# A change to a kernel

A Trainium2 kernel in raw Bass. Each change is traced through the code before it is run; then its result is given, and at the end why.

## The inputs

From the reference program:

~~~python
D_MODEL = 2048
BATCH = 1
SEQ = 256
DEPTH = 2
DEC_BATCH = 8
DEC_SEQ = 8
PAST_LEN = 2048
PAGE_SIZE = 128
N_A_LAYERS = DEPTH // 2
N_B_LAYERS = DEPTH - N_A_LAYERS
CONV_A_WIDTH = 31
FFN_CONV_WIDTH = 3
D_FF = ((8 * D_MODEL // 3 + 255) // 256) * 256
HEAD_DIM = 64
N_HEADS = D_MODEL // HEAD_DIM
N_KV_HEADS = max(1, N_HEADS // 8)
GROUP = N_HEADS // N_KV_HEADS
WINDOW = 128
BLOCK = WINDOW
DN_ALPHA = (2.0 * DEPTH) ** 0.25
DN_BETA = (8.0 * DEPTH) ** -0.25
LN_EPS = 1e-5
NEG_BIG = -1e30
kernel_name = 'yoco_conformer_swa_sink_decoder_step'
_drawn_inputs = setup_inputs
def setup_inputs(seed: int = 0) -> dict:
    key = jax.random.key(seed)
    ks = jax.random.split(key, 32)
    nrm = lambda k, shape, scale: jax.random.normal(k, shape, dtype=jnp.float32) * scale
    D, F, KVW = D_MODEL, D_FF, N_KV_HEADS * HEAD_DIM
    return {
        'x_prompt': nrm(ks[0], (BATCH, SEQ, D), 1.0),
        'x_sample': nrm(ks[1], (DEC_BATCH, DEC_SEQ, D), 1.0),
        'state_conv_a': nrm(ks[2], (N_A_LAYERS, DEC_BATCH, CONV_A_WIDTH - 1, D), 0.5),
        'state_ffn_conv': nrm(ks[3], (DEPTH, DEC_BATCH, FFN_CONV_WIDTH - 1, F), 1.0),
        'cache_k_win': nrm(ks[4], (DEC_BATCH, WINDOW, N_KV_HEADS, HEAD_DIM), 1.0),
        'cache_v_win': nrm(ks[5], (DEC_BATCH, WINDOW, N_KV_HEADS, HEAD_DIM), 1.0),
        'a_w_in': nrm(ks[6], (N_A_LAYERS, D, 2 * D), D ** -0.5),
        'a_b_in': nrm(ks[7], (N_A_LAYERS, 2 * D), 0.02),
        'a_w_dw': nrm(ks[8], (N_A_LAYERS, CONV_A_WIDTH, D), CONV_A_WIDTH ** -0.5),
        'a_b_dw': nrm(ks[9], (N_A_LAYERS, D), 0.02),
        'a_norm_g': 1.0 + nrm(ks[10], (N_A_LAYERS, D), 0.02),
        'a_norm_b': nrm(ks[11], (N_A_LAYERS, D), 0.02),
        'a_w_out': nrm(ks[12], (N_A_LAYERS, D, D), D ** -0.5 * DN_BETA),
        'a_b_out': nrm(ks[13], (N_A_LAYERS, D), 0.02),
        'w_kv': nrm(ks[14], (D, 2 * KVW), D ** -0.5),
        'b_w_q': nrm(ks[15], (N_B_LAYERS, D, N_HEADS * HEAD_DIM), D ** -0.5),
        'b_sinks': nrm(ks[16], (N_B_LAYERS, N_HEADS), 0.5),
        'b_w_o': nrm(ks[17], (N_B_LAYERS, N_HEADS * HEAD_DIM, D), (N_HEADS * HEAD_DIM) ** -0.5 * DN_BETA),
        'f_w_up': nrm(ks[18], (DEPTH, D, 2 * F), D ** -0.5),
        'f_w_dw': nrm(ks[19], (DEPTH, FFN_CONV_WIDTH, F), FFN_CONV_WIDTH ** -0.5),
        'f_b_dw': nrm(ks[20], (DEPTH, F), 0.02),
        'f_w_down': nrm(ks[21], (DEPTH, F, D), F ** -0.5 * DN_BETA),
        'ln_mix_g': 1.0 + nrm(ks[22], (DEPTH, D), 0.02),
        'ln_mix_b': nrm(ks[23], (DEPTH, D), 0.02),
        'ln_ffn_g': 1.0 + nrm(ks[24], (DEPTH, D), 0.02),
        'ln_ffn_b': nrm(ks[25], (DEPTH, D), 0.02),
    }
def setup_inputs(seed=0):
    import zlib
    import numpy as np
    out = dict(_drawn_inputs(seed))
    spreads = {}
    factors = {'a_b_dw': 5.772,
     'a_norm_g': 8.0,
     'a_norm_b': 8.0,
     'a_b_out': 3.623,
     'b_sinks': 4.59,
     'f_b_dw': 8.0}
    for name, (base, spread) in spreads.items():
        noise = np.random.default_rng([zlib.crc32(name.encode()), seed]).standard_normal(out[name].shape)
        drawn = base * np.exp(spread * noise) if base else spread * noise
        out[name] = __import__('jax').numpy.asarray(drawn.astype(out[name].dtype))
    for name, factor in factors.items():
        out[name] = (out[name] * factor).astype(out[name].dtype)
    return out
~~~

## The kernel

This version passes the check below. Parts that the changes do not touch are left out, as marked.

~~~python
from contextlib import ExitStack, nullcontext
from collections import namedtuple
import numpy as np
import concourse.bass as bass
from concourse import mybir
F32 = mybir.dt.float32
F32R = mybir.dt.float32r
ALU = mybir.AluOpType
ACT = mybir.ActivationFunctionType
AXX = mybir.AxisListType.X
P = 128
D = 2048
KD = D // P
SEQ = 256
NB, NQ = 8, 8
NS = NB * NQ
T = SEQ + NS
# ... lines 18 to 20 left out
LAYERS = 2
CW = 31
HIST = CW - 1
FW = 3
SEG = 8
NSEG = T // SEG
PSEG = SEQ // SEG
SEGW = HIST + SEG
HD = 64
NH = 32
WINDOW = 128
SKEYS = WINDOW + NQ
ALPHA = float((2.0 * LAYERS) ** 0.25)
EPS = 1e-5
QSCALE = float(HD ** -0.5)
BATCHES = [(0, 1), (1, 2), (2, 4), (4, 8), (8, 12), (12, 16)]
NBT = len(BATCHES)
POOL_TAPS = 12
# ... lines 39 to 41 left out
TX = T + 2
# ... lines 43 to 46 left out
GQ = KD // 2
UNITS = 2
# ... lines 49 to 68 left out
def columns(table):
    at, out = 0, {}
# ... lines 71 to 75 left out
def trunk_kernel(nc, io):
# ... lines 77 to 79 left out
    with ExitStack() as ctx:
        def sb(name, shape, dt=F32):
            return ctx.enter_context(nc.sbuf_tensor(name, shape, dt))
        def sem(name):
            return ctx.enter_context(nc.semaphore(name))
        def bank(name):
            return ctx.enter_context(nc.psum_tensor(name, [P, 512], F32))
        xr = sb("xr", [P, KD, T])
        xhx = sb("xh", [P, KD, TX], F32R)
        xlx = sb("xl", [P, KD, TX], F32R)
# ... lines 90 to 98 left out
        acc_sum, acc_sq, shift, rstd = (rows4[:, i, :] for i in range(4))
        probs_t = rows4[:, :, :].rearrange("p a b -> p (a b)")[:, 0:6 * P]
        ffn_in = sb("ffn_in", [P, KF, NB, FW - 1])
        ffn_out = sb("ffn_out", [P, KF, NB + 1, FW - 1])
        gate_s = sb("gate_s", [P, NB, FW - 1 + NQ])
        with nc.sbuf_tensor("conv_y", [P, KD, T], F32) as conv_y, \
                nc.sbuf_tensor("u_pad", [P, HIST + T], F32) as u_pad, \
                nc.sbuf_tensor("u_seg", [P, NSEG, SEGW], F32) as u_seg, \
                nc.sbuf_tensor("hist", [P, KD, NB, HIST], F32) as hist, \
                nc.sbuf_tensor("prods", [P, POOL_TAPS, T], F32) as prods:
            pass
        with nc.sbuf_tensor("k_t", [P, 2, T], F32) as k_t, \
# ... lines 111 to 122 stand in the diff
                nc.sbuf_tensor("ux", [P, 2, KD, TX], F32R) as ux:
            pass
        h_split = sb("h_split", [P, HALF, 2, T], F32R)
        hh, hl = h_split[:, :, 0, :], h_split[:, :, 1, :]
        uxh, uxl = ux[:, 0, :, :], ux[:, 1, :, :]
        unscaled = {1: (uxh, uxl, "mix", 0), 2: (xhx, xlx, "ffn", 0), 3: (uxh, uxl, "mix", 1)}
        acc = [bank("acc0"), bank("acc1")]
        sc = [bank("sc0"), bank("sc1")]
        pt = [bank("pt0"), bank("pt1")]
        ot = bank("ot")
        st = bank("st")
        def par(name):
            a, n, shape = pcols[name]
            return params[:, a:a + n].rearrange("p (i t) -> p i t", t=shape[1])
        def const(name):
            a, n, shape = ccols[name]
            v = consts[:, a:a + n]
            return v.rearrange("p (i t) -> p i t", t=shape[1]) if len(shape) == 2 else v
        ident, ones_mean, ones_tile = const("ident"), const("ones_mean"), const("ones_tile")
        v_t = work[:, :, :]
        probs_s = [ffn_out[:, :, :, :].rearrange("p a b c -> p (a b c)")[:, b * UNITS * SKEYS:(b + 1) * UNITS * SKEYS]
                   .rearrange("p (u k) -> p u k", u=UNITS) for b in range(2)]
        work_flat = work[:, :, :].rearrange("p a b -> p (a b)")
        s_probs_t, s_probs_tn = work_flat[:, 0:UNITS * P], work_flat[:, UNITS * P:2 * UNITS * P]
        s_negmax, s_rowsum, s_sinkexp = smx[:, 1, 4:6], smx[:, 2, 4:6], smx[:, 3, 4:6]
        s_denom, s_rdenom = smx[:, 4, 4:6], smx[:, 5, 4:6]
        rowmax, negmax = smx[:, 0, :], smx[:, 1, 0:4]
        rowsum, sinkexp = smx[:, 2, 0:4], smx[:, 3, 0:4]
        denom, rdenom = smx[:, 4, 0:4], smx[:, 5, 0:4]
        raw_loaded = [sem(f"raw_loaded{s}") for s in range(4)]
        hi_ready, lo_ready = sem("hi_ready"), sem("lo_ready")
        multiplied = sem("multiplied")
        bank_read = [sem("bank_read0"), sem("bank_read1")]
        x_loaded = [sem(f"x_loaded{b}") for b in range(NBT)]
        tables_loaded = sem("tables_loaded")
        rhs_hi_ready, rhs_ready = sem("rhs_hi_ready"), sem("rhs_ready")
        zero_ready = sem("zero_ready")
        hist_loaded, state_saved, useg_built = sem("hist_loaded"), sem("state_saved"), sem("useg_built")
        prod_ready, parts_joined = sem("prod_ready"), sem("parts_joined")
        products_summed, sum_taken = sem("products_summed"), sem("sum_taken")
        dve_taps, pool_taps, conv0_done = sem("dve_taps"), sem("pool_taps"), sem("conv0_done")
        shift_ready, shift_taken, shifted = sem("shift_ready"), sem("shift_taken"), sem("shifted")
        squared, square_added = sem("squared"), sem("square_added")
        sum_added, sq_added = sem("sum_added"), sem("sq_added")
        mean_taken = sem("mean_taken")
        mean_ready, mean_squared, moments_ready = sem("mean_ready"), sem("mean_squared"), sem("moments_ready")
        var_ready, std_ready, rstd_ready = sem("var_ready"), sem("std_ready"), sem("rstd_ready")
        centered, scaled, applied = sem("centered"), sem("scaled"), sem("applied")
        ffn_in_loaded, ffn_out_saved = sem("ffn_in_loaded"), sem("ffn_out_saved")
        gate_taken, taps_done, gelu_done = sem("gate_taken"), sem("taps_done"), sem("gelu_done")
        h_hi_ready, h_ready = sem("h_hi_ready"), sem("h_ready")
# ... lines 174 to 179 stand in the diff
        s_scores_ready, s_scores_read, s_step = sem("s_scores_ready"), sem("s_scores_read"), sem("s_step")
        s_exp_done, s_turned, s_taken = sem("s_exp_done"), sem("s_turned"), sem("s_taken")
        s_out_ready, s_out_read = sem("s_out_ready"), sem("s_out_read")
        att_hi_ready, att_ready = sem("att_hi_ready"), sem("att_ready")
        last_applied, y_saved = sem("last_applied"), sem("y_saved")
        ux_hi_ready, ux_ready, rows_ready = sem("ux_hi_ready"), sem("ux_ready"), sem("rows_ready")
        fix_step, gate_fixed = sem("fix_step"), sem("gate_fixed")
        mid_fix, mid_scaled, mid_shifted, mid_applied = (sem(f"mid_{n}") for n in ("fix", "scaled", "shifted", "applied"))
        late_scaled, late_shifted = sem("late_scaled"), sem("late_shifted")
        late_applied, late_hi_ready, late_ready = sem("late_applied"), sem("late_hi_ready"), sem("late_ready")
        def chunk(p, ip, par_, j):
            return 2 * p.base + 4 * ip + 2 * par_ + j
        def splits(p, ip, par_, j):
            if p.base == 0 and isinstance(ip, int) and ip == 0:
                return 2 * j + par_ + 1
            return chunk(p, ip, par_, j) + 1
        def group_done(p, ip, par_):
            return chunk(p, ip, par_, 0) + 2
        def bank_count(p, ip):
            return p.base // 2 + ip + 1
        RHS_X, RHS_CONV = 0, NBT
        ATT = [(slice(0, 2), slice(0, SEQ)), (slice(2, GQ), slice(0, SEQ)), (slice(0, GQ), slice(SEQ, T)),
               (slice(GQ, KD), slice(0, T))]
        def s_bank(h):
            return sc[0] if h > ROUNDS // 2 and h % 2 else st
# ... lines 205 to 216 left out
        after = {a.name: b for a, b in zip(order, order[1:])}
        block = ctx.enter_context(nc.Block())
        @block.sync
        def _(sp):
            def load(p, ip, par_, wait=True, chunks=(0, 1)):
                for j in chunks:
                    slot, n = 2 * par_ + j, p.kt * P
                    if wait:
                        sp.wait_ge(lo_ready, splits(p, ip - 1, par_, j) if p.base == 0 and isinstance(ip, int)
# ... lines 226 to 262 left out
        def _(pool):
# ... lines 264 to 272 left out
            pool.dma_start(io["kc_out"], io["k_cache"][:, NQ:WINDOW, :]).then_inc(kv_saved, 16)
            pool.dma_start(io["vc_out"], io["v_cache"][:, NQ:WINDOW, :]).then_inc(kv_saved, 16)
# ... lines 275 to 279 left out
            pool.wait_ge(multiplied, 2 * ph["w_kv"].base)
# ... lines 281 to 283 left out
            pool.dma_start(v_c[:, :, :], io["v_cache"].rearrange("n k c -> k n c")).then_inc(cache_loaded, 16)
            pool.wait_ge(bank_read[0], bank_count(ph["w_kv"], 1))
            pool.wait_ge(bank_read[1], bank_count(ph["w_kv"], 1))
# ... lines 287 to 294 left out
        def _(pe):
            def project_chunk(p, ip, par_, j, hi, lo, rhs_wait=None, width=T):
                slot = 2 * par_ + j
                if j == 0 and not (p.base == 0 and isinstance(ip, int) and ip == 0):
                    pe.wait_ge(bank_read[par_], bank_count(p, ip) - 1)
                pe.wait_ge(lo_ready, splits(p, ip, par_, j))
                for i in range(p.kt):
# ... lines 302 to 309 left out
                    mm = pe.matmul(out, wl, hi[:, k, 0:width], start=False, stop=last)
                mm.then_inc(multiplied, 1)
# ... lines 312 to 314 left out
            def project_first_pair(p, hi, lo, event):
                for par_ in range(2):
                    if p.base:
                        pe.wait_ge(bank_read[par_], bank_count(p, 0) - 1)
                for b, (first, end) in enumerate(BATCHES):
                    pe.wait_ge(rhs_ready, event + b + 1)
                    for par_ in range(2):
                        for k in range(first, end):
# ... lines 323 to 330 left out
                            mm = pe.matmul(out, wl, hi[:, k, :], start=False, stop=(k == KD - 1))
# ... lines 332 to 368 left out
            def finish_moments(p, n):
                pe.wait_ge(bank_read[1], bank_count(p, p.groups // 2 - 1))
# ... lines 371 to 374 left out
            def add_moments(i, between=None):
                first, last = isinstance(i, int) and i == 0, isinstance(i, int) and i == KD - 1
                pe.wait_ge(shifted, i + 1)
                mm = pe.matmul(st[:, 0:T], ones_mean, conv_y[:, i, :], start=first, stop=last)
                if last:
                    mm.then_inc(mean_ready, 1)
# ... lines 381 to 407 left out
            def ffn(l, before):
                for h in range(2):
                    up, down = ph[f"up{l}{h}"], ph[f"down{l}{h}"]
                    if h == 0:
                        project_chunk(up, 0, 0, 0, uxh, uxl, rhs_wait=(ux_ready, KD * 2 * l), width=TX)
                        finish_moments(before, 2 * l + 1)
                        project_chunk(up, 0, 0, 1, uxh, uxl, rhs_wait=(ux_ready, KD * 2 * l), width=TX)
# ... lines 415 to 426 left out
            project_chunk(p, 0, 0, 0, xhx, xlx, rhs_wait=(ux_ready, KD), width=TX)
            finish_moments(ph["down01"], 2)
            project_chunk(p, 0, 0, 1, xhx, xlx, rhs_wait=(ux_ready, KD), width=TX)
# ... lines 430 to 433 left out
            def turn_v():
                pe.wait_ge(bank_read[0], bank_count(ph["w_kv"], 1))
                pe.wait_ge(bank_read[1], bank_count(ph["w_kv"], 1))
# ... lines 437 to 441 left out
                for m in range(NB // UNITS):
                    dst, at = [pt[1], ot][m // 2], (m % 2) * 256
# ... lines 444 to 457 left out
            def turn_probs(pair, par_, first=False):
# ... lines 459 to 461 left out
                pe.wait_ge(softmax_step, 10 * t + 10)
# ... lines 463 to 466 left out
            def weigh_values(pair, par_, a, first=False):
# ... lines 468 to 476 left out
                for r in range(2):
                    mm = pe.matmul(ot[rows[r], P:2 * P], v_p[:, 1, head[r]], probs_t[:, (3 * r + 2) * P:(3 * r + 3) * P],
                                   start=False, stop=True)
                mm.then_inc(out_ready, 1)
            def sample_scores(h):
                a, batch = s_units(h)
                bank = s_bank(h)
                if h % (ROUNDS // 2) == 0:
                    for par_ in range(2):
                        pe.wait_ge(bank_read[par_], bank_count(ph["w_q"], (a + 1) * KD // 4 - 1))
                if h == 0:
                    pe.wait_ge(cache_loaded, 48)
                    pe.wait_ge(new_keys_placed, UNITS)
                if h == GQ // 2 + 1:
                    pe.wait_ge(scores_read, 2 * KD)
                elif h:
                    pe.wait_ge(s_out_read, UNITS * (h if h <= GQ // 2 else h - 1))
                for u, n in enumerate(batch):
                    for half in range(2):
                        rows = slice(HD * half, HD * half + HD)
                        q = q_s[rows, a, n, :, :].rearrange("p g q -> p (g q)")
                        mm = pe.matmul(bank[rows, u * SKEYS:(u + 1) * SKEYS], q, kc_t[rows, a, n, :],
                                       start=True, stop=True)
                mm.then_inc(s_scores_ready, 1)
            def sample_turn(h):
                bank = s_bank(h)
                pe.wait_ge(s_step, 6 * h + 6)
                for u in range(UNITS):
                    pe.transpose(bank[:, u * P:(u + 1) * P], probs_s[h % 2][:, u, cached(u)], ident)
                both = probs_s[h % 2].rearrange("p u k -> p (u k)")[:, WINDOW:WINDOW + UNITS * NQ]
                pe.transpose(bank[0:UNITS * NQ, UNITS * P:(UNITS + 1) * P], both, ident).then_inc(s_turned, 1)
            def sample_values(h):
                a, batch = s_units(h)
                bank = s_bank(h)
# ... lines 511 to 520 stand in the diff
                    sample_scores(h)
                project_chunk(p, ip, 0, 1, xhx, xlx, width=TX)
                turn_probs(ip - 1, 1)
                weigh_values(ip - 1, 0, a1, first=isinstance(ip, int) and ip == 1)
                scores(ip, 0, a2)
                project_chunk(p, ip, 1, 0, xhx, xlx, width=TX)
                if h is not None:
                    sample_turn(h)
                project_chunk(p, ip, 1, 1, xhx, xlx, width=TX)
                turn_probs(ip, 0)
                weigh_values(ip - 1, 1, a1)
# ... lines 532 to 534 left out
            project_chunk(p, 0, 0, 0, xhx, xlx, width=TX)
            turn_v()
            project_chunk(p, 0, 0, 1, xhx, xlx, width=TX)
            scores(0, 0, 0, first=True)
            project_group(p, 0, 1, xhx, xlx, width=TX)
# ... lines 540 to 583 left out
        def _(act):
            def split_hi(p, ip, par_, wait=True, chunks=(0, 1)):
                for j in chunks:
                    slot, n = 2 * par_ + j, p.kt * P
                    act.wait_ge(raw_loaded[slot], 16 * bank_count(p, ip))
                    if wait:
                        act.wait_ge(multiplied, chunk(p, ip, par_, j) - 3)
                    act.copy(w_hi[:, slot, 0:n], w_raw[:, slot, 0:n]).then_inc(hi_ready, 1)
# ... lines 592 to 604 left out
            def square(n, k, src, dst):
                act.wait_ge(shifted, KD * n + k + 1)
                act.activation(dst, src, ACT.Square).then_inc(squared, 1)
            def find_std(n):
                act.wait_ge(mean_ready, n + 1)
                act.copy(shift, st[:, 0:T]).then_inc(mean_taken, 1)
# ... lines 611 to 613 left out
                act.activation(rstd, rstd, ACT.Sqrt, bias=const("eps")).then_inc(std_ready, 1)
# ... lines 615 to 623 left out
            def late_affine(l, s):
                lo, hi = LATE[s]
                act.wait_ge(late_shifted, NLATE * l + s + 1)
                for k in range(lo, hi):
                    act.activation(xr[:, k, :], xr[:, k, :], ACT.Identity, bias=par("mix_b")[:, k + KD * l, :],
                                   scale=par("mix_g")[:, k + KD * l, :]).then_inc(late_applied, 1)
                act.wait_ge(late_applied, KD * l + hi)
                act.copy(xh[:, lo:hi, :], xr[:, lo:hi, :]).then_inc(late_hi_ready, 1)
            def norm(n, src, fn, g, b, l, nxt, rhs):
# ... lines 633 to 636 left out
                for bt, (lo, hi) in enumerate(BATCHES):
# ... lines 638 to 640 left out
                    for k in range(lo, hi):
                        act.activation(src[:, k, :], src[:, k, :], fn, bias=par(b)[:, k + KD * l, :],
                                       scale=par(g)[:, k + KD * l, :]).then_inc(applied, 1)
                    if rhs is not None:
                        act.wait_ge(applied, KD * m + hi)
                        act.copy(xh[:, lo:hi, :], src[:, lo:hi, :]).then_inc(rhs_hi_ready, 1)
# ... lines 647 to 649 left out
            for bt, (lo, hi) in enumerate(BATCHES):
                act.wait_ge(x_loaded[bt], 16)
                act.copy(xh[:, lo:hi, :], xr[:, lo:hi, :]).then_inc(rhs_hi_ready, 1)
# ... lines 653 to 667 left out
            def glu(i, end, first=False):
                act.wait_ge(multiplied, group_done(p, i, 0))
                act.activation(work[:, 0, :], acc[0][:, 0:T], ACT.Sigmoid, bias=par("b_in")[:, i + KD, :]
                               ).then_inc(bank_read[0], 1)
# ... lines 672 to 674 left out
                act.wait_ge(bank_read[1], bank_count(p, i))
# ... lines 676 to 684 left out
                act.copy(u_seg[:, PSEG:NSEG, HIST:SEGW],
                         u_pad[:, HIST + SEQ:HIST + T].rearrange("p (n q) -> p n q", q=NQ)).then_inc(useg_built, 1)
                act.wait_ge(useg_built, i + 1)
                act.dma_start(io["conv_state_out"][:, i], u_seg[:, PSEG - 1:NSEG, SEG:SEGW]).then_inc(state_saved, 16)
                for n in range(POOL_TAPS):
# ... lines 690 to 694 left out
                    act.activation(prods[:, n, :].rearrange("p (s q) -> p s q", q=SEG), u_seg[:, :, tap:tap + SEG],
                                   ACT.Identity, scale=par("w_dw")[:, i, tap:tap + 1]).then_inc(prod_ready, 1)
# ... lines 697 to 710 left out
            act.copy(prods[:, POOL_TAPS - 1, :], pt[0][:, 0:T]).then_inc(sum_taken, 1)
# ... lines 712 to 718 left out
            def residual(p, n):
# ... lines 720 to 722 left out
                if late:
# ... lines 724 to 726 left out
                    elif n == 2:
                        act.wait_ge(multiplied, 2 * p.base)
# ... lines 729 to 736 left out
                def body(ip, end):
# ... lines 738 to 744 left out
                    else:
# ... lines 746 to 748 left out
                        act.wait_ge(bank_read[1], bank_count(p, ip))
# ... lines 750 to 758 left out
            def ffn(l):
# ... lines 760 to 765 left out
                for h in range(2):
                    p = ph[f"up{l}{h}"]
                    def body(i, end, early=False, fixed=False):
# ... lines 769 to 774 left out
                        else:
                            act.wait_ge(multiplied, group_done(p, i, 0))
                        gate = acc[0][:, 0:T].rearrange("p (s q) -> p s q", q=SEG)
                        act.activation(work[:, 0, :], acc[0][:, 0:T], ACT.Identity, bias=par("f_b_dw")[:, tile, :],
                                       scale=taps[:, 2:3])
# ... lines 780 to 784 left out
                        act.wait_ge(bank_read[0], bank_count(p, i))
                        act.activation(work[:, 0, :], work[:, 0, :], ACT.Gelu).then_inc(gelu_done, 1)
                        act.wait_ge(bank_read[1], bank_count(p, i))
                        act.copy(hh[:, i, :], work[:, 1, :]).then_inc(h_hi_ready, 1)
# ... lines 789 to 801 left out
            def mid_affine(s):
                lo, hi = MID[s]
                act.wait_ge(mid_shifted, s + 1)
                for k in range(lo, hi):
                    act.activation(xr[:, k, :], xr[:, k, :], ACT.Identity, bias=par("ffn_b")[:, k, :],
                                   scale=par("ffn_g")[:, k, :]).then_inc(mid_applied, 1)
# ... lines 808 to 814 left out
            p = ph["w_q"]
            def take_probs(pair, par_):
                t = 2 * pair + par_
                act.wait_ge(probs_turned, t + 1)
                if not (isinstance(t, int) and t == 0):
                    act.wait_ge(out_ready, t)
                act.copy(probs_t[:, 0:3 * P], pt[0][:, 0:3 * P])
                act.copy(probs_t[:, 3 * P:6 * P], pt[1][:, 0:3 * P]).then_inc(probs_taken, 1)
            def exponentials(pair, par_, a):
                t = 2 * pair + par_
# ... lines 825 to 832 stand in the diff
                ex.then_inc(exp_done, 1)
            def sample_exponentials(h):
                a = s_units(h)[0]
# ... lines 836 to 842 stand in the diff
                if h == 0:
                    act.wait_ge(kv_saved, 64)
                else:
# ... lines 846 to 852 stand in the diff
            def q_pair(ip, a, h=None, end=False):
# ... lines 854 to 859 stand in the diff
                if h is not None:
                    sample_take_probs(h)
                if end:
                    act.wait_ge(multiplied, chunk(p, ip, 1, 0) + 1)
# ... lines 864 to 869 stand in the diff
                    act.wait_ge(s_out_read, NB)
                    att_hi(2)
                exponentials(ip, 1, a)
# ... lines 873 to 890 stand in the diff
            with act.Fori(1, KD // 4) as ip:
                q_pair(ip, 0)
            for ip in range(KD // 4, KD // 2):
                q_pair(ip, 1, h=ip - KD // 4, end=(ip == KD // 2 - 1))
            last = KD // 2 - 1
            p = ph["w_o0"]
            for g in range(KD):
                if 0 < g < 6:
                    mid_affine(g + 1)
                if g == 1:
# ... lines 901 to 914 left out
                if g == 11:
                    act.wait_ge(s_out_read, 2 * NB)
                    act.wait_ge(out_read, KD)
                    act.wait_ge(multiplied, 2 * p.base)
# ... lines 919 to 924 left out
        def _(dve):
# ... lines 926 to 949 left out
            def find_rstd(n):
                dve.wait_ge(moments_ready, n + 1)
                dve.wait_ge(mean_squared, n + 1)
                dve.tensor_tensor(rstd, ot[:, 0:T], work[:, 0, :], ALU.subtract).then_inc(var_ready, 1)
                dve.wait_ge(std_ready, n + 1)
                dve.reciprocal(rstd, rstd).then_inc(rstd_ready, 1)
# ... lines 956 to 959 left out
            def unscaled_lo(n, k):
                hi, lo, name, l = unscaled[n]
                dve.wait_ge(ux_hi_ready, (KD + 2) * (n - 1) + 2 + k + 1)
                dve.scalar_tensor_tensor(lo[:, k, 0:T], xr[:, k, :], par(name + "_g")[:, k + KD * l, :],
                                         hi[:, k, 0:T].bitcast(F32), ALU.mult, ALU.subtract).then_inc(ux_ready, 1)
# ... lines 965 to 982 left out
            def fix_gate(l, i):
# ... lines 984 to 986 left out
                dve.tensor_tensor(work[:, 1, :], acc[0][:, 0:T], rstd, ALU.mult).then_inc(fix_step, 1)
# ... lines 988 to 993 left out
            def fix_value(l, i):
                steps = 4 * (DEFERRED * l + i)
                dve.tensor_tensor(work[:, 1, :], acc[1][:, 0:T], rstd, ALU.mult).then_inc(fix_step, 1)
# ... lines 997 to 1000 left out
            def norm(n, src, nxt, rhs):
# ... lines 1002 to 1010 left out
                dve.tensor_tensor(rstd, ot[:, 0:T], work[:, 0, :], ALU.subtract).then_inc(var_ready, 1)
# ... lines 1012 to 1014 left out
                dve.reciprocal(rstd, rstd).then_inc(rstd_ready, 1)
                dve.wait_ge(rstd_ready, n + 1)
                def scale(bt):
                    lo, hi = BATCHES[bt]
                    dve.wait_ge(centered, NBT * m + bt + 1)
                    dve.tensor_tensor(src[:, lo:hi, :], src[:, lo:hi, :], over_tiles(rstd, hi - lo),
                                      ALU.mult).then_inc(scaled, 1)
# ... lines 1022 to 1036 left out
                if rhs is None:
                    lo, hi = BATCHES[-1]
                    dve.wait_ge(scaled, NBT * (m + 1))
                    for k in range(lo, hi):
                        at = k + KD * (LAYERS - 1)
# ... lines 1042 to 1118 left out
            def residual(p, scale, n, side_by_side=True):
# ... lines 1120 to 1132 left out
                dve.tensor_tensor(acc_sum, xr[:, 0, :], xr[:, 1, :], ALU.add).then_inc(sum_added, 1)
                dve.wait_ge(squared, KD * n + 2)
                dve.tensor_tensor(acc_sq, acc_sq, work[:, 1, :], ALU.add).then_inc(sq_added, 1)
# ... lines 1136 to 1142 left out
                def body(ip, end):
                    for par_ in range(2):
                        k = 2 * ip + par_
                        if end and par_ == 1:
# ... lines 1147 to 1150 left out
                            dve.wait_ge(multiplied, group_done(p, ip, par_))
                            dve.wait_ge(shifted, KD * (n + 1))
                            dve.tensor_tensor(xr[:, k, :], xr[:, k, :], acc[par_][:, 0:T], ALU.add
                                              ).then_inc(bank_read[par_], 1)
# ... lines 1155 to 1158 left out
                        dve.wait_ge(bank_read[par_], bank_count(p, ip))
# ... lines 1160 to 1163 left out
                        dve.tensor_tensor(acc_sum, acc_sum, xr[:, k, :], ALU.add).then_inc(sum_added, 1)
                        dve.wait_ge(squared, KD * n + k + 1)
                        dve.wait_ge(sq_added, (KD - 2) * (n - 1) + k - 1)
                        dve.tensor_tensor(acc_sq, acc_sq, work[:, 1, :], ALU.add).then_inc(sq_added, 1)
# ... lines 1168 to 1182 left out
            def ffn(l, n_norm, rhs):
# ... lines 1184 to 1187 left out
                for h in range(2):
                    p = ph[f"up{l}{h}"]
                    def body(i, end, early=False, fixed=False):
                        if fixed:
                            dve.wait_ge(multiplied, group_done(p, i, 0))
# ... lines 1193 to 1200 left out
                        dve.scalar_tensor_tensor(gy[:, 1:SEQ], acc[0][:, 0:SEQ - 1], taps[:, 1:2], gy[:, 1:SEQ],
                                                 ALU.mult, ALU.add).then_inc(taps_done, 1)
                        dve.scalar_tensor_tensor(gy_s, gate_s[:, :, 1:1 + NQ], taps[:, 1:2], gy_s,
                                                 ALU.mult, ALU.add).then_inc(taps_done, 1)
                        dve.wait_ge(taps_done, 3 * tile + 1)
                        dve.scalar_tensor_tensor(gy[:, 2:SEQ], acc[0][:, 0:SEQ - 2], taps[:, 0:1], gy[:, 2:SEQ],
                                                 ALU.mult, ALU.add).then_inc(taps_done, 1)
                        dve.wait_ge(taps_done, 3 * tile + 2)
                        dve.scalar_tensor_tensor(gy_s, gate_s[:, :, 0:NQ], taps[:, 0:1], gy_s,
                                                 ALU.mult, ALU.add).then_inc(bank_read[0], 1)
# ... lines 1211 to 1213 left out
                        dve.wait_ge(multiplied, group_done(p, i, 1))
# ... lines 1215 to 1217 left out
                        if fixed:
                            dve.scalar_tensor_tensor(work[:, 1, :], acc[1][:, 0:T], acc[1][:, T + 1:T + 2], gy,
                                                     ALU.add, ALU.mult).then_inc(bank_read[1], 1)
                        else:
                            dve.tensor_tensor(work[:, 1, :], gy, acc[1][:, 0:T], ALU.mult).then_inc(bank_read[1], 1)
# ... lines 1223 to 1240 left out
            def fix_bank(par_, steps):
                dve.tensor_tensor(acc[par_][:, 0:T], acc[par_][:, 0:T], rstd, ALU.mult).then_inc(mid_fix, 1)
                dve.wait_ge(mid_fix, steps + 1)
                dve.scalar_tensor_tensor(acc[par_][:, 0:T], mrow[:, :], acc[par_][:, T:T + 1], acc[par_][:, 0:T],
                                         ALU.mult, ALU.add).then_inc(mid_fix, 1)
                dve.wait_ge(mid_fix, steps + 2)
# ... lines 1247 to 1253 left out
            for ip, dst in enumerate([k_t, v_t]):
                for par_ in range(2):
                    dve.wait_ge(multiplied, group_done(p, ip, par_))
                    fix_bank(par_, 2 * (2 * ip + par_))
                    dve.tensor_scalar(dst[:, par_, :], acc[par_][:, 0:T], acc[par_][:, T + 1:T + 2], None, ALU.add
                                      ).then_inc(bank_read[par_], 1)
# ... lines 1260 to 1263 left out
            def softmax_max(pair, par_, a):
                t = 2 * pair + par_
                if not (isinstance(t, int) and t == 0):
                    dve.wait_ge(probs_turned, t)
                dist = const("dist").rearrange("p a b -> p (a b)")
                for r in range(2):
                    dve.wait_ge(scores_ready, 2 * t + r + 1)
                    dve.scalar_tensor_tensor(probs[:, r, :, :].rearrange("p a b -> p (a b)"), dist,
                                             const("negslope")[:, 8 * a + 8 * r + t, :], sc[r][:, 0:3 * P],
                                             ALU.mult, ALU.add).then_inc(scores_read, 1)
                dve.wait_ge(scores_read, 2 * t + 2)
                dve.tensor_reduce(rowmax, probs[:, :, :, :].rearrange("p a b c -> p (a b) c"), AXX, ALU.max
                                  ).then_inc(softmax_step, 1)
                dve.wait_ge(softmax_step, 10 * t + 1)
                rm = rowmax.rearrange("p (r c) -> p r c", c=3)
# ... lines 1279 to 1286 stand in the diff
                dve.tensor_tensor(denom, rowsum, sinkexp, ALU.add).then_inc(softmax_step, 1)
                dve.wait_ge(softmax_step, 10 * t + 5)
                dve.reciprocal(rdenom, denom).then_inc(softmax_step, 1)
                dve.wait_ge(softmax_step, 10 * t + 6)
                for r in range(2):
                    dve.tensor_scalar(probs[:, r, 0, :], probs[:, r, 0, :], rdenom[:, 2 * r:2 * r + 1], None,
                                      ALU.mult).then_inc(softmax_step, 1)
                    dve.tensor_scalar(probs[:, r, 1:3, :], probs[:, r, 1:3, :], rdenom[:, 2 * r + 1:2 * r + 2], None,
                                      ALU.mult).then_inc(softmax_step, 1)
            def take_out(pair, par_):
                t = 2 * pair + par_
# ... lines 1298 to 1311 stand in the diff
                if h == 0:
                    dve.wait_ge(ffn_out_saved, 16)
                elif h > 1:
                    dve.wait_ge(s_turned, h - 1)
                dve.wait_ge(s_scores_ready, h + 1)
                for u in range(UNITS):
                    dve.scalar_tensor_tensor(pr[:, u, :], const("dist_s")[:, u * WINDOW:u * WINDOW + SKEYS],
                                             const("negslope_s")[:, a, :],
                                             s_bank(h)[:, u * SKEYS:(u + 1) * SKEYS], ALU.mult, ALU.add
                                             ).then_inc(s_scores_read, 1)
# ... lines 1322 to 1328 stand in the diff
                dve.wait_ge(s_exp_done, h + 1)
                dve.tensor_tensor(s_denom, s_rowsum, s_sinkexp, ALU.add).then_inc(s_step, 1)
                dve.wait_ge(s_step, 6 * h + 3)
                dve.reciprocal(s_rdenom, s_denom).then_inc(s_step, 1)
                dve.wait_ge(s_step, 6 * h + 4)
                for u in range(UNITS):
                    dve.tensor_scalar(pr[:, u, :], pr[:, u, :], s_rdenom[:, u:u + 1], None, ALU.mult
                                      ).then_inc(s_step, 1)
            def sample_take_out(h):
                a, batch = s_units(h)
                dve.wait_ge(s_out_ready, h + 1)
                for half in range(2):
                    rows = slice(HD * half, HD * half + HD)
                    for u, n in enumerate(batch):
                        at = u * P + HD * half
                        cp = dve.tensor_copy(qo[rows, GQ * a:GQ * (a + 1), SEQ + n * NQ:SEQ + (n + 1) * NQ],
                                             s_bank(h)[rows, at:at + HD].rearrange("p (t q) -> p t q", q=NQ))
                        if half == 1:
                            cp.then_inc(s_out_read, 1)
# ... lines 1348 to 1352 left out
            def q_pair(ip, a, h=None, end=False, start=False):
# ... lines 1354 to 1364 left out
                if end:
                    att_lo(0)
                    att_lo(1)
                take_q(ip, 1, a)
                if not start:
                    take_out(ip - 1, 1)
                if h is not None:
                    sample_take_out(h)
                if end:
                    att_lo(2)
                softmax_max(ip, 1, a)
# ... lines 1376 to 1381 stand in the diff
            for ip in range(KD // 4, KD // 2):
                q_pair(ip, 1, h=ip - KD // 4, end=(ip == KD // 2 - 1))
            last = KD // 2 - 1
            p = ph["w_o0"]
            for g in range(KD):
                if g == 0:
                    take_out(last, 0)
                    softmax_divide(last, 1)
                if g == 1:
                    sample_max(4)
                if g == 2:
# ... lines 1393 to 1420 left out
_OUT = {
# ... lines 1422 to 1426 left out
    "kc_out": (NB, WINDOW - NQ, 4 * HD),
    "vc_out": (NB, WINDOW - NQ, 4 * HD),
}
def _stream(w):
    k, n = w.shape
    return w.reshape(k // P, P, n // P, P).transpose(2, 1, 0, 3).reshape(n // P, P, k)
def _feature_tiles(v):
    v = v.reshape(v.shape[:-1] + (v.shape[-1] // P, P))
    return np.moveaxis(np.moveaxis(v, -1, 0), -1, 1)
def _pack(table, values):
    cols = []
    for name, shape in table:
        v = np.asarray(values[name], np.float32)
        cols.append(np.broadcast_to(v, (P,) + v.shape[1:]).reshape(P, -1))
    return np.concatenate(cols, axis=1)
def _constants():
    row = np.arange(P, dtype=np.float32)[:, None]
    col = np.arange(P, dtype=np.float32)[None, :]
    own = np.where(row >= col, row - col, MASKED)
    before = np.where(col >= row, WINDOW + row - col, MASKED)
    q = (np.arange(P) % NQ).astype(np.float32)[:, None]
    key = np.arange(SKEYS, dtype=np.float32)[None, :]
    d = WINDOW + q - key
    dist_s = np.where((d >= 0) & (d <= WINDOW), d, MASKED)
    slopes = np.float32(2.0) ** (np.float32(-8.0) * np.arange(1, NH + 1, dtype=np.float32) / np.float32(NH))
    return {
# ... lines 1453 to 1461 stand in the diff
    from concourse.bass_utils import run_bass_kernel_spmd as _run
    a = {k: np.asarray(v) for k, v in inputs.items()}
    tokens = np.concatenate([a["x_prompt"].reshape(SEQ, D), a["x_sample"].reshape(NS, D)])
    wq = a["b_w_q"][0].reshape(D, 2, 2, 8, HD).transpose(0, 1, 3, 2, 4).reshape(D, D)
    wo = a["b_w_o"][0].reshape(2, 2, 8, HD, D).transpose(0, 2, 1, 3, 4).reshape(D, D)
    arrays = {"x": _feature_tiles(tokens.T[None].transpose(0, 2, 1))[:, :, 0]}
    w_in = _stream(a["a_w_in"][0])
    arrays["w_in"] = w_in.reshape(2, KD, P, D)[::-1].transpose(1, 0, 2, 3).reshape(2 * KD, P, D)
    arrays["w_out"] = _stream(a["a_w_out"][0])
    arrays["w_kv"], arrays["w_q"] = _stream(a["w_kv"]), _stream(wq)
    arrays["w_o0"], arrays["w_o1"] = _stream(wo[:D // 2]), _stream(wo[D // 2:])
    for l in range(LAYERS):
        up = _stream(a["f_w_up"][l]).reshape(2, KF, P, D)
        for h in range(2):
            part = slice(h * HALF, (h + 1) * HALF)
            arrays[f"up{l}{h}"] = up[:, part].transpose(1, 0, 2, 3).reshape(2 * HALF, P, D)
            arrays[f"down{l}{h}"] = _stream(a["f_w_down"][l][h * HALF * P:(h + 1) * HALF * P])
    arrays["conv_state"] = _feature_tiles(a["state_conv_a"][0])
    arrays["ffn_state"] = np.stack([_feature_tiles(s) for s in a["state_ffn_conv"]])
    kc = a["cache_k_win"].reshape(NB, WINDOW, 2, P)
    arrays["k_cache_t"] = kc.transpose(3, 2, 0, 1)
    arrays["k_cache"] = a["cache_k_win"].reshape(NB, WINDOW, 4 * HD)
    arrays["v_cache"] = a["cache_v_win"].reshape(NB, WINDOW, 4 * HD)
    def per_layer(v):
        v = np.stack([_feature_tiles(x) for x in v], axis=1)
        return v.reshape(P, -1, 1)
    sinks = a["b_sinks"][0]
# ... lines 1489 to 1516 left out
    new = [tokens_of(o["k_new"]), tokens_of(o["v_new"])]
# ... lines 1518 to 1522 left out
~~~

## The check

Each version is built for the chip and then run in the instruction-level simulator with its race detector on. The run must end, and the outputs must be finite and agree with the reference within bounds. A version can fail by a data race, a semaphore race, a deadlock, NaN or inf, wrong values, a read of memory that it has not written, or a refusal by the build. The simulator fills memory that was never written with NaN and refuses most reads of bytes that still belong to an earlier tile. The race detector takes semaphore waits and drains, with what follows from them, as order. Queue order serves between TensorE's matmuls and transposes, except in the row-tile case below; on another engine it does not order a compute instruction's write after an earlier compute instruction's read, whatever the distance. It also counts as data races, when nothing orders them, two engines on one PSUM bank and 32-partition quadrant, reads included; two matmuls from different row tiles of one tiling mode into one bank and quadrant; and two Pool instructions in which different Q7 cores both read or both write the same 16 partitions, the cores being counted from each operand's start partition. A wait on an engine's compute instruction covers its earlier compute instructions. Most reads of SBUF or PSUM bytes last written under another tensor's name are refused, padding included.

## Change 1, to the kernel above

~~~diff
--- before.py
+++ after.py
@@ -111,12 +111,15 @@
                 nc.sbuf_tensor("kc_t", [P, 2, NB, SKEYS], F32) as kc_t, \
                 nc.sbuf_tensor("v_c", [P, NB, 4 * HD], F32) as v_c, \
                 nc.sbuf_tensor("v_p", [P, 2, 4 * HD], F32) as v_p, \
-                nc.sbuf_tensor("v_n", [P, NB, 4 * HD], F32) as v_n, \
+                nc.sbuf_tensor("v_n", [P, NB // UNITS, 4 * HD], F32) as v_n, \
                 nc.sbuf_tensor("qo", [P, KD, T], F32) as qo, \
                 nc.sbuf_tensor("q_st", [P, 2, SEQ], F32) as q_st, \
                 nc.sbuf_tensor("q_s", [P, 2, NB, 8, NQ], F32) as q_s, \
                 nc.sbuf_tensor("probs", [P, 2, 3, P], F32) as probs, \
                 nc.sbuf_tensor("smx", [P, 6, 6], F32) as smx, \
+                nc.sbuf_tensor("q_shift", [P, T], F32) as q_shift, \
+                nc.sbuf_tensor("sinks_raw", [P, NH + 2, 1], F32) as sinks_raw, \
+                nc.sbuf_tensor("q_cols", [P, 2], F32) as q_cols, \
                 nc.sbuf_tensor("mrow", [P, T], F32) as mrow:
             pass
         with nc.sbuf_tensor("behind_h", [P, DEFERRED, 2, T], F32R), \
@@ -174,6 +177,7 @@
         cache_loaded, kv_saved = sem("cache_loaded"), sem("kv_saved")
         v_transposed, v_taken = sem("v_transposed"), sem("v_taken")
         new_keys_placed, q_ready = sem("new_keys_placed"), sem("q_ready")
+        q_shift_ready, sinks_scaled, q_cols_taken = sem("q_shift_ready"), sem("sinks_scaled"), sem("q_cols_taken")
         scores_ready, scores_read, softmax_step = sem("scores_ready"), sem("scores_read"), sem("softmax_step")
         exp_done, probs_turned, probs_taken = sem("exp_done"), sem("probs_turned"), sem("probs_taken")
         out_ready, out_read = sem("out_ready"), sem("out_read")
@@ -511,10 +515,10 @@
                 pe.wait_ge(s_taken, h + 1)
                 heads, new = slice(2 * a * HD, 2 * (a + 1) * HD), slice(0, UNITS * NQ)
                 for u, n in enumerate(batch):
-                    out = bank[:, u * P:(u + 1) * P]
-                    pe.matmul(out, v_c[:, n, heads], s_probs_t[:, u * P:(u + 1) * P], start=True, stop=False)
-                    mm = pe.matmul(out, v_n[new, n, heads], s_probs_tn[new, 0:P], start=False, stop=True)
-                mm.then_inc(s_out_ready, 1)
+                    pe.matmul(bank[:, u * P:(u + 1) * P], v_c[:, n, heads], s_probs_t[:, u * P:(u + 1) * P],
+                              start=True, stop=False)
+                pe.matmul(bank[:, 0:UNITS * P], v_n[new, batch[0] // UNITS, heads], s_probs_tn[new, :],
+                          start=False, stop=True).then_inc(s_out_ready, 1)
             def q_pair(ip, a1, a2, h=None):
                 project_chunk(p, ip, 0, 0, xhx, xlx, width=TX)
                 if h is not None:
@@ -825,8 +829,8 @@
                 act.wait_ge(softmax_step, 10 * t + 4)
                 for r in range(2):
                     act.activation(probs[:, r, 0, :], probs[:, r, 0, :], ACT.Exp, bias=negmax[:, 2 * r:2 * r + 1],
-                                   accum_out=rowsum[:, 2 * r:2 * r + 1])
-                    act.activation(probs[:, r, 1:3, :], probs[:, r, 1:3, :], ACT.Exp,
+                                   scale=QSCALE, accum_out=rowsum[:, 2 * r:2 * r + 1])
+                    act.activation(probs[:, r, 1:3, :], probs[:, r, 1:3, :], ACT.Exp, scale=QSCALE,
                                    bias=negmax[:, 2 * r + 1:2 * r + 2], accum_out=rowsum[:, 2 * r + 1:2 * r + 2])
                     ex = act.activation(sinkexp[:, 2 * r:2 * r + 2], negmax[:, 2 * r:2 * r + 2], ACT.Exp,
                                         bias=par("sinks")[:, 8 * a + 8 * r + t, :])
@@ -836,7 +840,7 @@
                 act.wait_ge(s_step, 6 * h + 2)
                 for u in range(UNITS):
                     act.activation(probs_s[h % 2][:, u, :], probs_s[h % 2][:, u, :], ACT.Exp, bias=s_negmax[:, u:u + 1],
-                                   accum_out=s_rowsum[:, u:u + 1])
+                                   scale=QSCALE, accum_out=s_rowsum[:, u:u + 1])
                 act.activation(s_sinkexp, s_negmax, ACT.Exp, bias=par("sinks_s")[:, a, :]).then_inc(s_exp_done, 1)
             def sample_take_probs(h):
                 act.wait_ge(s_turned, h + 1)
@@ -846,7 +850,19 @@
                     act.wait_ge(s_out_ready, h)
                 act.copy(s_probs_t, s_bank(h)[:, 0:UNITS * P])
                 new = slice(0, UNITS * NQ)
-                act.copy(s_probs_tn[new, 0:P], s_bank(h)[new, UNITS * P:(UNITS + 1) * P]).then_inc(s_taken, 1)
+                for u in range(UNITS):
+                    cp = act.activation(s_probs_tn[new, u * P:(u + 1) * P], s_bank(h)[new, UNITS * P:(UNITS + 1) * P],
+                                        ACT.Identity, scale=const("own_rows")[new, u:u + 1])
+                cp.then_inc(s_taken, 1)
+            def find_q_shift(ip, par_):
+                t = 2 * ip + par_
+                if not (isinstance(t, int) and t == 0):
+                    act.wait_ge(bank_read[1 - par_], bank_count(p, ip) - (1 if par_ == 0 else 0))
+                act.wait_ge(multiplied, group_done(p, ip, par_))
+                act.copy(q_cols[:, :], acc[par_][:, T:TX]).then_inc(q_cols_taken, 1)
+                act.wait_ge(q_cols_taken, t + 1)
+                act.activation(q_shift[:, :], mrow[:, :], ACT.Identity, bias=q_cols[:, 1:2], scale=q_cols[:, 0:1]
+                               ).then_inc(q_shift_ready, 1)
             def att_hi(b):
                 tiles, cols = ATT[b]
                 act.copy(xh[:, tiles, cols], qo[:, tiles, cols]).then_inc(att_hi_ready, 1)
@@ -854,6 +870,7 @@
                 nxt = (after[p.name], 0) if end else (p, ip + 1)
                 if h is not None:
                     sample_exponentials(h)
+                find_q_shift(ip, 0)
                 split_hi(*nxt, 0)
                 take_probs(ip - 1, 1)
                 exponentials(ip, 0, a)
@@ -864,6 +881,7 @@
                     act.wait_ge(out_read, GQ)
                     att_hi(0)
                     att_hi(1)
+                find_q_shift(ip, 1)
                 split_hi(*nxt, 1)
                 take_probs(ip, 0)
                 if end:
@@ -873,18 +891,17 @@
             act.wait_ge(v_transposed, 1)
             act.copy(v_p[:, :, :], pt[0][:, :].rearrange("p (b c) -> p b c", b=2))
             new = slice(0, UNITS * NQ)
-            own_n = v_n[:, :, :].rearrange("p (d i u) c -> p d i u c", i=2, u=UNITS)
             for d, src in enumerate([pt[1], ot]):
-                for u in range(UNITS):
-                    cp = act.activation(own_n[new, d, :, u, :], src[new, :].rearrange("p (i c) -> p i c", i=2),
-                                        ACT.Identity, scale=const("own_rows")[new, u:u + 1])
+                cp = act.copy(v_n[new, 2 * d:2 * d + 2, :], src[new, :].rearrange("p (i c) -> p i c", i=2))
             cp.then_inc(v_taken, 1)
+            find_q_shift(0, 0)
             split_hi(p, 1, 0)
             exponentials(0, 0, 0)
             for u in range(UNITS):
                 act.copy(own(kc_t[:, :, :, :])[:, :, :, u, new_keys(u)],
                          own(k_t[:, :, SEQ:T].rearrange("p a (n q) -> p a n q", q=NQ))[:, :, :, u, :]
                          ).then_inc(new_keys_placed, 1)
+            find_q_shift(0, 1)
             split_hi(p, 1, 1)
             take_probs(0, 0)
             exponentials(0, 1, 0)
@@ -1279,8 +1296,9 @@
                 dve.tensor_tensor(rm[:, :, 1:2], rm[:, :, 1:2], rm[:, :, 2:3], ALU.max).then_inc(softmax_step, 1)
                 dve.wait_ge(softmax_step, 10 * t + 2)
                 for r in range(2):
-                    dve.tensor_scalar(negmax[:, 2 * r:2 * r + 2], rm[:, r, 0:2], par("sinks")[:, 8 * a + 8 * r + t, :],
-                                      -1.0, ALU.max, ALU.mult).then_inc(softmax_step, 1)
+                    at = 8 * a + 8 * r + t
+                    dve.tensor_scalar(negmax[:, 2 * r:2 * r + 2], rm[:, r, 0:2], sinks_raw[:, at, :],
+                                      -QSCALE, ALU.max, ALU.mult).then_inc(softmax_step, 1)
             def softmax_divide(pair, par_):
                 t = 2 * pair + par_
                 dve.wait_ge(exp_done, t + 1)
@@ -1298,14 +1316,16 @@
                 dve.wait_ge(out_ready, t + 1)
                 dve.tensor_copy(qo[:, t, 0:SEQ], ot[:, 0:SEQ]).then_inc(out_read, 1)
             def take_q(ip, par_, a):
+                t = 2 * ip + par_
                 dve.wait_ge(multiplied, group_done(p, ip, par_))
-                fix_bank(par_, 2 * (4 + 2 * ip + par_))
-                c2 = acc[par_][:, T + 1:T + 2]
-                dve.tensor_scalar(q_st[:, par_, :], acc[par_][:, 0:SEQ], c2, QSCALE, ALU.add, ALU.mult
+                dve.tensor_tensor(acc[par_][:, 0:T], acc[par_][:, 0:T], rstd, ALU.mult).then_inc(mid_fix, 1)
+                dve.wait_ge(q_shift_ready, t + 1)
+                dve.wait_ge(mid_fix, 8 + t + 1)
+                dve.tensor_tensor(q_st[:, par_, :], acc[par_][:, 0:SEQ], q_shift[:, 0:SEQ], ALU.add
                                   ).then_inc(q_ready, 1)
-                dve.tensor_scalar(q_s[:, a, :, 2 * ip + par_ - 8 * a, :],
-                                  acc[par_][:, SEQ:T].rearrange("p (n q) -> p n q", q=NQ), c2, QSCALE,
-                                  ALU.add, ALU.mult).then_inc(bank_read[par_], 1)
+                dve.tensor_tensor(q_s[:, a, :, t - 8 * a, :], acc[par_][:, SEQ:T].rearrange("p (n q) -> p n q", q=NQ),
+                                  q_shift[:, SEQ:T].rearrange("p (n q) -> p n q", q=NQ), ALU.add
+                                  ).then_inc(bank_read[par_], 1)
             def sample_max(h):
                 a = s_units(h)[0]
                 pr = probs_s[h % 2]
@@ -1322,7 +1342,7 @@
                 dve.wait_ge(s_scores_read, UNITS * (h + 1))
                 dve.tensor_reduce(s_negmax, pr, AXX, ALU.max).then_inc(s_step, 1)
                 dve.wait_ge(s_step, 6 * h + 1)
-                dve.tensor_scalar(s_negmax, s_negmax, par("sinks_s")[:, a, :], -1.0, ALU.max, ALU.mult
+                dve.tensor_scalar(s_negmax, s_negmax, sinks_raw[:, NH + a, :], -QSCALE, ALU.max, ALU.mult
                                   ).then_inc(s_step, 1)
             def sample_divide(h):
                 pr = probs_s[h % 2]
@@ -1376,6 +1396,10 @@
                 split_lo(*nxt, 1)
                 if not end:
                     softmax_divide(ip, 1)
+            for name, at, n in (("sinks", 0, NH), ("sinks_s", NH, 2)):
+                dve.tensor_scalar(sinks_raw[:, at:at + n, :], par(name), 1.0 / QSCALE, None,
+                                  ALU.mult).then_inc(sinks_scaled, 1)
+            dve.wait_ge(sinks_scaled, 2)
             q_pair(0, 0, start=True)
             with dve.Fori(1, KD // 4) as ip:
                 q_pair(ip, 0)
@@ -1453,9 +1477,9 @@
         "ident": np.eye(P), "ones_mean": np.full((P, P), 1.0 / D),
         "ones_tile": np.full((P, P), 1.0 / P), "dist": np.stack([own, before, own], axis=1),
         "dist_s": np.concatenate([dist_s, dist_s[:, 0:WINDOW]], axis=1),
-        "eps": np.full((P, 1), EPS), "negslope": -slopes[None, :, None],
+        "eps": np.full((P, 1), EPS), "negslope": -slopes[None, :, None] / QSCALE,
         "own_rows": (np.arange(P)[:, None] // NQ == np.arange(UNITS)[None, :]),
-        "negslope_s": -np.repeat(slopes.reshape(2, 2 * 8), NQ, axis=1).T[:, :, None],
+        "negslope_s": -np.repeat(slopes.reshape(2, 2 * 8), NQ, axis=1).T[:, :, None] / QSCALE,
     }
 def kernel(**inputs):
     import concourse.bacc as _bacc
~~~

### Trace

1. The diff, in order.
 - `v_n` shrinks from 8 to 4 blocks of 256. `q_shift` [128, 320], `sinks_raw` [128, 34, 1] and `q_cols` [128, 2] are new in SBUF.
 - New semaphores: `q_shift_ready`, `sinks_scaled`, `q_cols_taken`.
 - `sample_values`: two cached-value matmuls, then one N=256 matmul for the new keys.
 - `exponentials` and `sample_exponentials` take `scale=QSCALE`.
 - `sample_take_probs` writes two masked blocks of `s_probs_tn`.
 - `find_q_shift` is new on ScalarE. It reads `acc[par_]` and `mrow`, and writes `q_cols` and `q_shift`.
 - The `v_n` fill becomes a plain copy. `find_q_shift(0, 0)` and `(0, 1)` join the start.
 - `softmax_max` and `sample_max` use `sinks_raw` and `-QSCALE`.
 - `take_q` replaces `fix_bank` with one multiply in the bank plus two adds.
 - VectorE fills `sinks_raw`. The slopes are divided by `QSCALE`.

2. Space. `v_n` gives back 4·256·4 = 4096 bytes per partition. The new tensors need 1280 + 136 + 8 = 1424 bytes. Use falls, so a size sum is not needed.

3. `v_n` contents. `turn_v` puts block m in `[pt[1], ot][m // 2]` at `(m % 2) * 256`. The copy sends bank d to blocks 2d and 2d+1, so m = 0..3 land in blocks 0..3, 16 partitions each. The read uses `batch[0] // UNITS`. The old view `(d i u)` gave n = 2m+u, so the index fits a batch of two neighbours; the body of `s_units` is left out. Every byte read has a writer under the name `v_n`.

4. The mask moved from values to probabilities. `both` is flat columns 128..143 of the two 136-wide rows: 128..135 are new keys of u=0, and 136..143 are the first eight of u=1, which `dist_s` sliced at 128 makes the new keys. After the turn these are rows 0..7 and 8..15. `own_rows[:, u]` is one exactly there, so block u holds only its own sample's probabilities. `s_probs_tn` is `work_flat[:, 256:512]`, inside the 640 columns of `work`, and 256 columns match the output `bank[:, 0:256]`. `s_taken` comes from the second activation, which covers the first. The mask is sound.

5. Does the combined matmul add to both halves? By hand for h=0, bank `st`: u=0 has `start=True`, clearing the bits and writing columns 0:128. u=1 also has `start=True` and writes columns 128:256. The Trainium skill's PSUM page says that such a first matmul clears the bits of the whole 2 KiB bank in the quadrants it writes, whichever columns it names. So the bits of 0:128 are clear, and those of 128:256 are set. The third matmul has `start=False` on 0:256: it overwrites 0:128 and adds in 128:256. For u=0 the cached part `v_c` × `s_probs_t` is lost. The old order closed each group before opening the next. The same happens at every h to the even sample of each pair, in both halves of heads. By the written bits, those attention outputs are finite and wrong.

6. Scaling. Scores are now unscaled q·k plus distance times slope/QSCALE. The maximum is taken against `sinks_raw` = sink/QSCALE and multiplied by -QSCALE, giving the old `negmax`. `Exp(QSCALE*x + negmax)` equals the old exponent, and the sink term keeps `par("sinks")`. `sinks_raw` is written in full (0:32, 32:34), and `sinks_scaled` ≥ 2 is waited for before `q_pair(0, 0, start=True)`. The index 8a+8r+t is that of the old code. This closes.

7. Arithmetic of `take_q`. The old result was acc·rstd + mrow·acc[T] + acc[T+1], times QSCALE. The new one is acc·rstd + q_shift with q_shift = mrow·q_cols[0] + q_cols[1], unscaled. These agree. `mid_fix` stands at 8 after four two-step fixes for k and v. Each t now adds one, so waits are 9 at t=0, 16 at t=7 and 24 at t=15, matching `8 + t + 1`.

8. Reuse of `q_shift` and `q_cols`. For t=1 ScalarE waits for `bank_read[0]` ≥ bank_count(0), raised by VectorE's last add of t=0. For t=2 it waits for `bank_read[1]` ≥ bank_count(1) - 1, raised by t=1's. That add follows a wait for `q_shift_ready`, so the earlier read of `q_cols` is also covered. `q_cols_taken` counts t+1. No reuse hazard remains.

9. Is the read of `acc[par_]` in `find_q_shift` ordered with VectorE's work on that bank? ScalarE: `act.wait_ge(multiplied, group_done(p, ip, par_))`, then `act.copy(q_cols[:, :], acc[par_][:, T:TX])`. VectorE: `dve.wait_ge(multiplied, group_done(p, ip, par_))`, then `dve.tensor_tensor(acc[par_][:, 0:T], acc[par_][:, 0:T], rstd, ALU.mult)`. Both start on the same count. The wait for `q_shift_ready` stands after the multiply, so it holds only the adds. `q_cols_taken` has only ScalarE's own wait in the printed lines.

10. Can another chain order the pair? Take par_=1, ip=3. ScalarE runs `exponentials(ip, 0, a)`, then `find_q_shift(ip, 1)`, then `split_hi(*nxt, 1)`. VectorE's `split_lo(*nxt, 1)`, which would need that split, stands after `softmax_max(ip, 1, a)` and so after `take_q(ip, 1, a)`. An earlier divide would use `exp_done` of t=6, raised before the ScalarE copy. At the last pair (ip=7), `att_lo(0)` and `att_lo(1)` pair with `att_hi` calls that precede `find_q_shift(ip, 1)` too. In reverse, ScalarE waits for `bank_read[0]` of the same pair, while VectorE's multiply of par_=1 comes after that. Neither precedes the other. A few VectorE lines of `q_pair` are left out, but those seen give no later ScalarE event.

11. The columns differ (0:320 against 320:322), so no bytes overlap. The bank and all four quadrants are the same. The PSUM page calls for ordering by bank and quadrant between ScalarE and VectorE, whatever the address, and the check counts such a pair as a race.

12. Forecast. Two faults stand. The unordered ScalarE read and VectorE read/write of one accumulator bank occurs from the first q tile on, and rests on missing order instead of timing. The lost cached contribution in `sample_values` comes later in the run. The bank conflict should be met first.

Verdict before the run: it fails with a data race (chance of passing: 3 in 100).

### Result

The version failed with a data race.

~~~text
PsumBankConflict: PSUM bank conflict (core 0): Activation READ(acc0) and the earlier DVE WRITE(acc0) both use PSUM bank 0, partitions 0-31, and nothing orders them: the earlier instruction is DVE instruction #1240 and engine Activation is only synchronized with DVE instructions through #1235.
Prior Instruction I-10194 : DVE TensorTensor wait:S[multiplied]>=346 out=[dt.float32@acc0_set:[[512, 128], [1, 320]]] in=[dt.float32@acc0_set:[[512, 128], [1, 320]], dt.float32@rows4_set+960:[[1280, 128], [1, 320]]] op=AluOpType.mult  update:S[mid_fix]++1
Current Instruction I-7583 : ACT TensorCopy wait:S[multiplied]>=346 out=[dt.float32@q_cols_set:[[2, 128], [1, 2]]] in=[dt.float32@acc0_set+320:[[512, 128], [1, 2]]]  update:S[q_cols_taken]++1
~~~

## Trying a fix

Steps 9 to 11 found this: DVE #1240 is the `rstd` multiply in `take_q`, the Activation `TensorCopy` is the `q_cols` copy, and both wait only for `multiplied` >= 346. Synchronization ends at #1235. The multiply needs a wait for `q_cols_taken`. Step 5's `start` slip is mended too.

~~~diff
--- before.py
+++ after.py
@@ -515,9 +515,10 @@
                 pe.wait_ge(s_taken, h + 1)
                 heads, new = slice(2 * a * HD, 2 * (a + 1) * HD), slice(0, UNITS * NQ)
+                pe.matmul(bank[:, 0:UNITS * P], v_n[new, batch[0] // UNITS, heads], s_probs_tn[new, :],
+                          start=True, stop=False)
                 for u, n in enumerate(batch):
-                    pe.matmul(bank[:, u * P:(u + 1) * P], v_c[:, n, heads], s_probs_t[:, u * P:(u + 1) * P],
-                              start=True, stop=False)
-                pe.matmul(bank[:, 0:UNITS * P], v_n[new, batch[0] // UNITS, heads], s_probs_tn[new, :],
-                          start=False, stop=True).then_inc(s_out_ready, 1)
+                    mm = pe.matmul(bank[:, u * P:(u + 1) * P], v_c[:, n, heads], s_probs_t[:, u * P:(u + 1) * P],
+                                   start=False, stop=True)
+                mm.then_inc(s_out_ready, 1)
             def q_pair(ip, a1, a2, h=None):
                 project_chunk(p, ip, 0, 0, xhx, xlx, width=TX)
@@ -1319,4 +1320,5 @@
                 t = 2 * ip + par_
                 dve.wait_ge(multiplied, group_done(p, ip, par_))
+                dve.wait_ge(q_cols_taken, t + 1)
                 dve.tensor_tensor(acc[par_][:, 0:T], acc[par_][:, 0:T], rstd, ALU.mult).then_inc(mid_fix, 1)
                 dve.wait_ge(q_shift_ready, t + 1)
~~~

The multiply now follows the column copy. No new cycle arises: the later `q_shift_ready` wait already needed that copy, and no printed ScalarE line waits for `mid_fix`. The combined matmul, put first, sets the bits of all 256 columns, so both cached products add. Counts and space stay as they were. The left-out `s_units` and VectorE lines of `q_pair` remain the risk, with a further fault behind the first. Chance of passing: 82 in 100.

The patched version stopped with an error in the simulator.

~~~text
RuntimeError: I-3870: start=False matmul into st outside an open accumulation group in that PSUM bank (none started, already stopped, or the data belongs to another group): missing start=True?
~~~

### A second try, on top of the first

The first fault is gone from view: this stop is another, made by the first patch. The message names `st` and I-3870, a `start=False` matmul outside an open group. `s_bank` gives `st` at h=0. There `sample_values` opens one group over columns 0:256. The u=0 cached matmul then carries `stop=True`, which closes the group although u=1 has still to add. The u=1 matmul, with `start=False` and columns 128:256, likely is I-3870: "already stopped" fits it. The message does not give the operands, so this match is inferred. Reordering was sound for the written bits, but only the last of the three matmuls may close the group. Setting `stop` at `u == UNITS - 1` supplies that; `start=True` on u=1 would instead clear the bits and discard the new-key product.

~~~diff
--- before.py
+++ after.py
@@ -519,5 +519,5 @@
                 for u, n in enumerate(batch):
                     mm = pe.matmul(bank[:, u * P:(u + 1) * P], v_c[:, n, heads], s_probs_t[:, u * P:(u + 1) * P],
-                                   start=False, stop=True)
+                                   start=False, stop=(u == UNITS - 1))
                 mm.then_inc(s_out_ready, 1)
             def q_pair(ip, a1, a2, h=None):
~~~

The group now opens once over 0:256, stays open through u=0 and closes at u=1, whose increment of `s_out_ready` releases the reader. Both cached products fall on columns that the first matmul wrote, so both add. No count or size changes. The remaining risk is a simulator rule that ties the closing matmul to its own columns, leaving 0:128 open when it is read, or a later fault not yet reached. Chance of passing: 77 in 100.

The patched version passed the check.

The pass confirms that the bank race and the simulator's refusal are gone; on a chip the patched version was not run. The wait cures the race and gives up the overlap of the ScalarE copy with the VectorE multiply. That u=1 was the refused matmul is borne out: only its predecessor's `stop` changed. No run tested the mend of step 5 alone, so the pass does not prove that it was needed.

## Why change 1 failed

The deciding rule is in the check and on the PSUM page of the Trainium skill: two engines in one bank and quadrant must be ordered, whatever the columns. Before the change `fix_bank` and the adds read the spare columns on VectorE itself, so ScalarE did not enter the bank in these steps. That page reports error 1004 and wrong reads when such accesses overlap, so on a chip the run can end in that error with wrong values (not run).

The second message rests on a rule of the simulator: for these matmuls of `sample_values`, `start=False` needs an open accumulation group in the bank, and `stop=True` closes it. The same page says that the closing flag has no observable effect on hardware. The sums of the first try's order would therefore be right by the written bits alone.

The trace in hindsight. The forecast was right. Steps 9 to 11 decided it and hold. Step 10 worked through par_=1 at ip=3, while the message names acc0, and it rested partly on left-out lines of VectorE's `q_pair`. The first result settles that doubt for the pair it names. The run stopped there, so it says nothing about the par_=1 pair at ip=3; the wait in `take_q` covers both.

The second fault, in step 5, was not reached by that run, and no run shows its wrong values. The patched version does not have it. The first try's forecast counted only the written bits and missed the simulator's open group.

To carry over. When a change brings a second engine into a PSUM bank and quadrant that another engine reads or writes, check that waits or drains order the two accesses, reads included and whatever the columns. A shared wait on the matmul count orders neither against the other. When matmuls of one group are reordered, move `start` to the first and `stop` to the last.
